# A change to a kernel

A Trainium2 kernel in raw Bass for eight cores. Each change is traced through the code before it is run; then its result is given, and at the end why.

## The inputs

From the reference program:

~~~python
D_MODEL = 1024
BATCH = 4
SEQ = 8192
DEPTH = 1
DEC_BATCH = 8
DEC_SEQ = 32
PAST_LEN = 4096
CHUNK = 64
D_MIX = D_MODEL
M_HEADS = 4
M_DIM = (D_MIX // 2) // M_HEADS
A_HEADS = 8
A_KV_HEADS = 2
A_GROUP = A_HEADS // A_KV_HEADS
A_DIM = (D_MIX // 2) // A_HEADS
WINDOW = 128
WIN_CHUNKS = WINDOW // CHUNK
D_FF = 4 * D_MODEL
EPS = 1e-6
M_W = M_HEADS * M_DIM
A_QW = A_HEADS * A_DIM
A_KW = A_KV_HEADS * A_DIM
SPLITS = (M_W, M_W, M_W, M_W, M_HEADS, M_HEADS, A_QW, A_KW, A_KW)
N_IN = sum(SPLITS)
def setup_inputs(seed: int = 0) -> dict:
    key = jax.random.key(seed)
    ks = jax.random.split(key, 24)
    f32 = jnp.float32
    wb = min(WINDOW, PAST_LEN)
    def nrm(k, shape, scale):
        return jax.random.normal(k, shape, f32) * scale
    b_i = nrm(ks[13], (DEPTH, M_HEADS), 0.1)
    b_f = jnp.linspace(3.0, 6.0, M_HEADS, dtype=f32)[None, :] + nrm(ks[14], (DEPTH, M_HEADS), 0.1)
    return {
        'x_prompt': nrm(ks[0], (BATCH, SEQ, D_MODEL), 1.0),
        'x_sample': nrm(ks[1], (DEC_BATCH, DEC_SEQ, D_MODEL), 1.0),
        'c_prompt': nrm(ks[2], (BATCH, D_MODEL), 1.0),
        'c_sample': nrm(ks[3], (DEC_BATCH, D_MODEL), 1.0),
        'cache_swa_k': nrm(ks[4], (DEPTH, DEC_BATCH, wb, A_KV_HEADS, A_DIM), 1.0),
        'cache_swa_v': nrm(ks[5], (DEPTH, DEC_BATCH, wb, A_KV_HEADS, A_DIM), 1.0),
        'state_mlstm_C': nrm(ks[6], (DEPTH, DEC_BATCH, M_HEADS, M_DIM, M_DIM), 0.1),
        'state_mlstm_n': nrm(ks[7], (DEPTH, DEC_BATCH, M_HEADS, M_DIM), 0.1),
        'state_mlstm_m': nrm(ks[8], (DEPTH, DEC_BATCH, M_HEADS), 1.0),
        'w_ada': nrm(ks[9], (DEPTH, D_MODEL, 6 * D_MODEL), 0.5 * D_MODEL ** -0.5),
        'b_ada': nrm(ks[10], (DEPTH, 6 * D_MODEL), 0.02),
        'g_norm1': 1.0 + nrm(ks[11], (DEPTH, D_MODEL), 0.02),
        'w_in': nrm(ks[12], (DEPTH, D_MODEL, N_IN), D_MODEL ** -0.5),
        'b_gates': jnp.concatenate([b_i, b_f], axis=-1),
        'g_q': 1.0 + nrm(ks[15], (DEPTH, A_DIM), 0.02),
        'g_k': 1.0 + nrm(ks[16], (DEPTH, A_DIM), 0.02),
        'sinks': nrm(ks[17], (DEPTH, A_HEADS), 0.5),
        'g_mlstm_out': 1.0 + nrm(ks[18], (DEPTH, M_HEADS, M_DIM), 0.02),
        'w_out': nrm(ks[19], (DEPTH, D_MIX, D_MODEL), D_MIX ** -0.5),
        'g_norm2': 1.0 + nrm(ks[20], (DEPTH, D_MODEL), 0.02),
        'w_up': nrm(ks[21], (DEPTH, D_MODEL, D_FF), D_MODEL ** -0.5),
        'w_down': nrm(ks[22], (DEPTH, D_FF, D_MODEL), D_FF ** -0.5),
    }
~~~

## The kernel

This version passes the check below. Parts that the changes do not touch are left out, as marked.

~~~python
import numpy as np
from contextlib import ExitStack
import concourse.bass as bass
import concourse.mybir as mybir
from concourse.bass_utils import run_bass_kernel_spmd
F32 = mybir.dt.float32
BF16 = mybir.dt.bfloat16
AF = mybir.ActivationFunctionType
ALU = mybir.AluOpType
AX = mybir.AxisListType
D = 1024
KC = 8
# ... lines 13 to 21 left out
def build_program(NM, NP):
    nc = bass.Bass("TRN2", target_bir_lowering=False)
    es = ExitStack()
    NPT, NMT = NP // 512, NM // 512
    NBLK = 4 * NMT
# ... lines 27 to 50 left out
    with es:
# ... lines 52 to 93 left out
        vsw = [sb("vsw%d" % i, [128, 2, 65], BF16) for i in range(5)]
# ... lines 95 to 156 left out
        def tensor_program(e):
# ... lines 158 to 257 left out
            def akvg(k):
                e.wait_ge(S("d_hg"), k + 1)
                rel = ("d_kn", 1 if k == 0 else 2) if k in (0, NBLK) else ("a_akv", 3 * (k + 1) + 3)
# ... lines 261 to 270 left out
            def gates_a(k):
                T = Tk(k)
                e.wait_ge(S("a_g"), 2 * k + 2)
                pb = ring(("gt", k), "d_gt", 10 * k + 10)
                e.matmul(pb[0:T, 0:4], lhsT=maskT[0:T, 0:T], rhs=lf[0:T, 0, :], start=True, stop=True)
                e.matmul(pb[0:4, 4:5], lhsT=lf[0:T, 0, :], rhs=ones_f[0:T, 0:1], start=True, stop=True).then_inc(S("p_nf"), 1)
# ... lines 277 to 336 left out
            def pv(k, kv):
# ... lines 338 to 342 left out
                for g in range(4):
                    for ti in range(2):
                        ks, Tb = (prev(k), 128) if ti == 0 else (slot(k), T)
                        i = e.matmul(pa[0:T, g * 65:(g + 1) * 65], lhsT=Pm[2 * kv + ti][0:Tb, g * 128:g * 128 + T], rhs=vsw[ks][0:Tb, kv, :], start=(ti == 0), stop=(ti == 1))
# ... lines 347 to 368 left out
            def ffn(k, x):
                u, groups = ffn_upto(k, x, pos)
                for kind, s in groups:
                    if kind == "up":
                        q = 16 * u + s // 4
                        if s == 0:
                            e.wait_ge(S("d_h2g"), u + 1)
                        if s % 4 == 0:
                            e.wait_ge(S("ld_fs%d" % (q % 2)), 16 * (q // 2 + 1))
                        pb = fring(("up", u, s), "a_re", 32 * u + s + 1)
                        for kc in range(KC):
                            i = e.matmul(pb, lhsT=fs[q % 2][:, kc, (s % 4) * 128:(s % 4 + 1) * 128], rhs=h2T[u % 2][:, kc, :], start=(kc == 0), stop=(kc == KC - 1))
                        i.then_inc(S("p_up"), 1)
                    elif kind == "ups":
                        if s == 0:
                            e.wait_ge(S("d_h2s"), 1)
                        pb = fring(("ups", s), "a_us", s + 1)
                        for m in range(4):
                            for kc in range(KC):
                                i = e.matmul(pb[:, m * TS:(m + 1) * TS], lhsT=fs[s % 2][:, kc, m * 128:(m + 1) * 128], rhs=h2s[:, kc, :], start=(kc == 0), stop=(kc == KC - 1))
                        i.then_inc(S("p_us"), 1)
                    elif kind == "dn":
                        c, g = divmod(s, 4)
                        q = 16 * u + 8 + c
                        if g == 0:
                            e.wait_ge(S("ld_fs%d" % (q % 2)), 16 * (q // 2 + 1))
                            pb = fring(("dn", u, c), "d_y", 8 * u + c + 1)
                        if c == 0:
                            e.wait_ge(S("d_sq"), 32 * u + 8 * g + 8)
                        pb = bank(place[("dn", u, c)])
                        w = fs[q % 2].rearrange("p a b -> p (a b)").rearrange("p (j n) -> p j n", n=128)
                        for j in range(8 * g, 8 * g + 8):
                            i = e.matmul(pb, lhsT=w[:, j, :], rhs=uT[:, j, :], start=(j == 0), stop=(j == 31))
                        if g == 3:
                            i.then_inc(S("p_dn"), 1)
                    else:
                        if s == 0:
                            e.wait_ge(S("d_us"), 8)
                        pb = fring(("dns", s), "d_ys", s + 1)
                        w = fs[s % 2].rearrange("p a b -> p (a b)").rearrange("p (j n) -> p j n", n=128)
                        for j in range(32):
                            i = e.matmul(pb[:, 0:TS], lhsT=w[:, j, :], rhs=uTs[:, j, :], start=(j == 0), stop=(j == 31))
                        i.then_inc(S("p_ds"), 1)
# ... lines 412 to 425 left out
                    if b == 3:
                        pgates_c(t)
                    if t + 1 < NPT:
                        n1(4 * t + 4 + b, 128)
                    if b == 1:
                        pgates_a(t)
                    if b == 2:
                        pgates_b(t)
                for b in range(4):
                    pkv(t, b, C_V, "pv4", "d_vp", "p_vp")
                if t == NPT - 2:
                    for j in range(4, 8):
                        mod(j)
            pstate(NPT - 1)
            tokmm(ring(("pkv", 0), "a_akv", 3), hTp[(NPT - 1) % 2][:, :, 384:512], C_AK, 256, 128).then_inc(S("p_pkv"), 1)
            kt(0, 128)
            kt(1, 128)
            n1(ni(0), TS)
            n1(ni(1), 128)
            akvg(0)
            gates_a(0)
            kt(2, TS)
            gates_b(0)
            gates_c(0)
            ring_state["pool"] = list(range(2, 8))
            ring_state["at"] = 0
            for k in range(NBLK + 6):
                main = k <= NBLK
                if k == 0:
                    e.wait_ge(S("ld_winb"), 16)
                if main:
                    aq(k)
                if 1 <= k <= NBLK + 1:
                    mt(k - 1)
                ffn(k, 1)
                if main:
                    qk(k, C_Q, "q", "a_q", "p_q")
                ffn(k, 2)
                if 1 <= k <= NBLK + 1:
                    if k == 1:
                        e.wait_ge(S("d_wout"), 1)
                    wo(k - 1, 0)
                if main:
                    qk(k, C_K, "k", "a_k", "p_k")
                ffn(k, 3)
                if 1 <= k <= NBLK + 1:
                    wo(k - 1, 1)
                ffn(k, 4)
                if main:
                    vv(k)
                    ffn(k, 5)
                    qtr(k)
                    scores(k)
                    ffn(k, 6)
                    oo(k)
                    ktr(k)
                    ffn(k, 7)
                    lg(k, 0)
                    if k + 2 <= NBLK:
                        n1(ni(k + 2), 128)
                    ffn(k, 8)
                    lg(k, 1)
                    state(k)
                    ffn(k, 9)
                    lg(k, 2)
                    num(k)
                    ffn(k, 10)
                    lg(k, 3)
                ffn(k, 11)
                if k == 0:
                    for j in range(8, 12):
                        mod(j)
                if k == 1:
                    e.wait_ge(S("d_dg"), KC)
                    pp = ring2(("ga1",), "d_fold", 1)
                    for c in range(KC):
                        i = e.matmul(pp[:, c // 4, (c % 4) * 128:(c % 4 + 1) * 128], lhsT=ones_f[:, :], rhs=sq[:, c, :], start=True, stop=True)
                    i.then_inc(S("p_ga1"), 1)
                if k < NBLK:
                    akvg(k + 1)
# ... lines 506 to 517 stand in the diff
                    ffn(k, 15)
                    gates_c(k + 1)
                ffn(k, 16)
        def scalar_program(e):
            last = {"sq": None}
            def act(out, in_, func, sem=None, **kw):
                i = e.activation(out=out, in_=in_, func=func, **kw)
                if sem is not None:
                    i.then_inc(S(sem), 1)
                return i
            def sq_free():
                if last["sq"] is not None:
                    e.wait_ge(S(last["sq"][0]), last["sq"][1])
            def sq1(i_, x, T):
                sq_free()
                act(sq[:, :, 0:T], x, AF.Square, "a_sq1")
                last["sq"] = ("d_r1", i_ + 1)
            def rstd1(i_, T):
                e.wait_ge(S("p_n1"), i_ + 1)
                act(rs1[:, 0:T], bank(place[("n1", i_)])[:, 0:T], AF.Ln, "a_rs1", scale=1.0 / D, bias=EPS)
                e.wait_ge(S("a_rs1"), 2 * i_ + 1)
                act(rs1[:, 0:T], rs1[:, 0:T], AF.Exp, "a_rs1", scale=-0.5)
            def sq2(k):
                T = Tk(k)
                e.wait_ge(S("d_x2"), 2 * k + 2)
                sq_free()
                act(sq[:, :, 0:T], x2v(k), AF.Square, "a_sq2")
                last["sq"] = ("d_r2", k + 1)
            def rstd2(k):
                T = Tk(k)
                e.wait_ge(S("p_n2"), k + 1)
                act(rs2[:, 0:T], bank(place[("n2", k)])[:, 0:T], AF.Ln, "a_rs2", scale=1.0 / D, bias=EPS)
                e.wait_ge(S("a_rs2"), 2 * k + 1)
                act(rs2[:, 0:T], rs2[:, 0:T], AF.Exp, "a_rs2", scale=-0.5)
            def px(t, b):
                return xr[t % 2][:, :, b * 128:(b + 1) * 128]
            def pre_sq(t, b):
                if b == 0:
                    e.wait_ge(S("ld_xr%d" % (t % 2)), 16 * (t // 2 + 1))
                sq1(4 * t + b, px(t, b), 128)
            def pre_pass(t):
                e.wait_ge(S("d_h1"), 4 * t + 4)
                if t == 0:
                    e.wait_ge(S("d_gam"), 1)
                for c in range(KC):
                    i = act(hTp[t % 2][:, c, :], hTp[t % 2][:, c, :], AF.Identity, scale=gam[:, 0, 0, c:c + 1], bias=modT[:, c, 0:1])
                i.then_inc(S("a_hgp"), 1)
            def pre_g(t):
                e.wait_ge(S("d_gtp"), 11 * t + 1)
                act(lf[:, :, :], gz[:, :, 4:8], AF.Exp, "a_gp", scale=-1.0)
                e.wait_ge(S("a_gp"), 2 * t + 1)
                act(lf[:, :, :], lf[:, :, :], AF.Ln, "a_gp", bias=1.0)
            def pre_k(t, b):
                e.wait_ge(S("p_kp4"), 4 * t + b + 1)
                act(Kp4[b], bank(place[("pk", t, b)]), AF.Copy, "a_kp4", scale=KSCALE)
            def pre_e(t):
                e.wait_ge(S("d_gtp"), 11 * t + 11)
                act(E[t % 2][:, :], G[:, :], AF.Exp, "a_ep")
            def akv(k, pkey, sem, n, sl, T):
                e.wait_ge(S(sem), n)
                p = bank(place[pkey])
                act(vsw[sl][0:T, :, 0:64], p[0:T, 128:256].rearrange("p (k d) -> p k d", d=64), AF.Copy, "a_akv")
                e.wait_ge(S("p_kt"), k + 2)
                act(knb[0:T, :, :, :], p[0:T, 0:128].rearrange("p (k d) -> p k d", d=64).unsqueeze(2).to_broadcast([T, 2, 2, 64]), AF.Copy, "a_akv")
                if k == 1:
                    e.wait_ge(S("kv_outs"), 32)
                act(knf[0:T, :], p[0:T, 0:128], AF.Square, "a_akv")
            def krs(k, sl, T):
                e.wait_ge(S("d_kr"), k + 2)
                act(rks[0:T, sl, :], rks[0:T, sl, :], AF.Ln, "a_krs", scale=1.0 / 64, bias=EPS)
                e.wait_ge(S("a_krs"), 2 * k + 3)
                act(rks[0:T, sl, :], rks[0:T, sl, :], AF.Exp, "a_krs", scale=-0.5)
            def kts(j, sl, T):
                e.wait_ge(S("p_kt"), j + 1)
                src = bank(place[("kt", j)]).bitcast(BF16)[:, 0:256].rearrange("p (k t) -> p k t", t=128)[:, :, 0:T]
                if j == 0:
                    act(kTs[sl][:, :, 0:T], src, AF.Copy, "a_kts")
                else:
                    act(kTs[sl][:, :, 0:T], src, AF.Identity, "a_kts", scale=gkp[:, 0:1])
            def gates_ln(k):
                T = Tk(k)
                e.wait_ge(S("d_gt"), 10 * k + 1)
                act(lf[0:T, 0, :], gz[0:T, 0, 4:8], AF.Exp, "a_g", scale=-1.0)
                e.wait_ge(S("a_g"), 2 * k + 1)
                act(lf[0:T, 0, :], lf[0:T, 0, :], AF.Ln, "a_g", bias=1.0)
# ... lines 603 to 670 left out
            def ffn(k, x):
                u, groups = ffn_upto(k, x, pos)
                for kind, s in groups:
                    if kind == "up":
                        e.wait_ge(S("p_up"), 32 * u + s + 1)
                        if u == 0 and s == 0:
                            e.wait_ge(S("st_outs"), 48)
                        act(uT[:, s, :], bank(place[("up", u, s)]), AF.Relu, "a_re")
                    elif kind == "ups":
                        e.wait_ge(S("p_us"), s + 1)
                        act(uTs[:, 4 * s:4 * s + 4, :], bank(place[("ups", s)])[:, 0:4 * TS].rearrange("p (m t) -> p m t", t=TS), AF.Relu, "a_us")
# ... lines 682 to 684 left out
            e.wait_ge(S("ld_ck"), 32)
            act(knb[:, :, :, :], knf[:, :].rearrange("p (k d) -> p k d", d=64).unsqueeze(2).to_broadcast([128, 2, 2, 64]), AF.Copy, "a_ckb")
            for b in range(4):
                pre_sq(0, b)
                rstd1(b, 128)
            pre_pass(0)
            for t in range(NPT):
                nxt = t + 1 < NPT
                pre_g(t)
                for b in range(4):
                    if nxt:
                        pre_sq(t + 1, b)
                    pre_k(t, b)
                    if nxt and b > 0:
                        rstd1(4 * t + 4 + b - 1, 128)
                    if b == 3:
                        pre_e(t)
                if nxt:
                    rstd1(4 * t + 7, 128)
                    pre_pass(t + 1)
            kts(0, 4, 128)
            akv(-1, ("pkv", 0), "p_pkv", 1, 0, 128)
            kts(1, 0, 128)
            krs(-1, 0, 128)
            e.wait_ge(S("ld_xs"), 16)
            sq1(ni(0), x1v(0), TS)
            rstd1(ni(0), TS)
            e.wait_ge(S("ld_xb1"), 16)
            sq1(ni(1), x1v(1), 128)
            rstd1(ni(1), 128)
            e.wait_ge(S("d_gt"), 1)
            akv(0, ("akv", 0), "p_akv", 1, 3, TS)
            gates_ln(0)
            krs(0, 3, TS)
            kts(2, 3, TS)
            gates_e(0)
            for k in range(NBLK + 6):
                main = k <= NBLK
                end = 1 <= k <= NBLK + 1
                if main:
                    cbf(k)
                    aq_sq(k)
                if end:
                    mt(k - 1)
                ffn(k, 1)
                if main:
                    aq_rs(k)
                    qk(k, "q", qT, "p_q", "a_q", 1.0)
                ffn(k, 2)
                if main:
                    qk(k, "k", kT, "p_k", "a_k", KSCALE)
                ffn(k, 3)
                if k + 2 <= NBLK:
                    e.wait_ge(S("ld_xb%d" % (k % 2)), 16 * ((k + 2 + 1) // 2))
                    sq1(ni(k + 2), x1v(k + 2), 128)
                ffn(k, 4)
                ffn(k, 5)
                if end:
                    sq2(k - 1)
                ffn(k, 6)
                if main:
                    gate_exp(k)
                    kp(k)
                ffn(k, 7)
                if main:
                    ex(k, 0)
                if k + 2 <= NBLK:
                    rstd1(ni(k + 2), 128)
                ffn(k, 8)
                if main:
                    gate_sig(k)
                    ex(k, 1)
                ffn(k, 9)
                if main:
                    ex(k, 2)
                    ssq(k)
                ffn(k, 10)
                if main:
                    ex(k, 3)
                    fac(k)
# ... lines 765 to 772 stand in the diff
                ffn(k, 13)
                if k < NBLK:
                    krs(k + 1, slot(k + 1), 128)
                    kts(k + 3, slot(k + 1), 128)
                ffn(k, 14)
                ffn(k, 15)
                if k < NBLK:
                    gates_e(k + 1)
                if k == 1:
                    last["sq"] = ("p_ga1", 1)
                ffn(k, 16)
        def vector_program(e):
            def tt(out, a, b, op, sem=None):
                i = e.tensor_tensor(out=out, in0=a, in1=b, op=op)
                if sem is not None:
                    i.then_inc(S(sem), 1)
            def ts(out, a, s1, op, sem=None, s2=None, op1=None):
                i = e.tensor_scalar(out=out, in0=a, scalar1=s1, scalar2=s2, op0=op) if op1 is None else e.tensor_scalar(out=out, in0=a, scalar1=s1, scalar2=s2, op0=op, op1=op1)
                if sem is not None:
                    i.then_inc(S(sem), 1)
            def stt(out, a, s, b, op0, op1, sem=None):
                i = e.scalar_tensor_tensor(out=out, in0=a, scalar=s, in1=b, op0=op0, op1=op1)
                if sem is not None:
                    i.then_inc(S(sem), 1)
            def cp(out, a, sem=None):
                i = e.tensor_copy(out=out, in_=a)
                if sem is not None:
                    i.then_inc(S(sem), 1)
            def red(out, a, op, sem):
                e.tensor_reduce(out=out, in_=a, axis=AX.X, op=op).then_inc(S(sem), 1)
            def r1(i_, T):
                e.wait_ge(S("a_sq1"), i_ + 1)
                if i_ > 0:
                    e.wait_ge(S("d_h1"), i_)
                red(rs1[:, 0:T], sq[:, :, 0:T].rearrange("p c t -> p t c"), ALU.add, "d_r1")
            def h1(i_, x, dst, T):
                e.wait_ge(S("a_rs1"), 2 * i_ + 2)
                tt(dst, x, rs1[:, 0:T].unsqueeze(1).to_broadcast([128, KC, T]), ALU.mult, "d_h1")
            def mod_add(j):
                e.wait_ge(S("p_mod"), j + 1)
                tt(modT[:, 4 * j:4 * j + 4, :], bank(place[("mod", j)])[:, 0:8].rearrange("p (j r) -> p j r", r=2), badaT[:, 4 * j:4 * j + 4].unsqueeze(2).to_broadcast([128, 4, 2]), ALU.add, "d_mod")
            def gammas(n, gT, sc0):
                for r in range(2):
                    stt(gam[:, n, r, :], modT[:, sc0:sc0 + 8, r], 1.0, gT[:], ALU.add, ALU.mult, "d_gam" if r == 1 else None)
            def px(t, b):
                return xr[t % 2][:, :, b * 128:(b + 1) * 128]
            def pre_h(t, b):
                if b == 0 and t >= 2:
                    e.wait_ge(S("p_vp"), 4 * t - 4)
                h1(4 * t + b, px(t, b), hTp[t % 2][:, :, b * 128:(b + 1) * 128], 128)
            def pre_z(t):
                e.wait_ge(S("p_z"), t + 1)
                tt(gz[:, :, :], bank(place[("z", t)])[:, 0:32].rearrange("p (b g) -> p b g", g=8), bgb[:, :].unsqueeze(1).to_broadcast([128, 4, 8]), ALU.add, "d_gtp")
            def pre_nf(t):
                e.wait_ge(S("p_nfp"), t + 1)
                g0 = pairs[place[("gtp", t)]][:, 0, :]
                cp(A12[:, 16:32], g0[:, 0:16], "d_gtp")
                e.wait_ge(S("d_gtp"), 11 * t + 2)
                tt(A12[:, 0:16].rearrange("p (b h) -> p b h", h=4), gz[:, :, 0:4], A12[:, 16:32].rearrange("p (b h) -> p b h", h=4), ALU.add, "d_gtp")
            def pre_m(t):
                e.wait_ge(S("p_atp"), t + 1)
                pp = pairs[place[("gtp", t)]]
                red(bm[:, :], pp[0:4, 1, :], ALU.max, "d_gtp")
                e.wait_ge(S("d_gtp"), 11 * t + 4)
                tt(M4[:, :], bm[:, :], mu[:, :], ALU.max, "d_gtp")
                e.wait_ge(S("d_gtp"), 11 * t + 5)
                ts(RH[:, 0:4], ident_f[0:4, 0:4], M4[:, 0:1], ALU.mult, "d_gtp")
                ts(RH[:, 4:8], ident_f[0:4, 0:4], mu[:, 0:1], ALU.mult, "d_gtp")
                e.wait_ge(S("d_gtp"), 11 * t + 7)
                tt(mu[:, :], M4[:, :], pp[0:4, 0, 16:17], ALU.subtract, "d_gtp")
            def pre_g(t):
                e.wait_ge(S("p_mbp"), t + 1)
                cp(MB[:, :], pairs[place[("gtp", t)]][:, 0, 256:264], "d_gtp")
                e.wait_ge(S("d_gtp"), 11 * t + 9)
                tt(G[:, 0:16].rearrange("p (b h) -> p b h", h=4), A12[:, 0:16].rearrange("p (b h) -> p b h", h=4), MB[:, 0:4].unsqueeze(1).to_broadcast([128, 4, 4]), ALU.subtract, "d_gtp")
                tt(G[:, 16:20], MB[:, 4:8], MB[:, 0:4], ALU.subtract, "d_gtp")
            def pre_v(t, b):
                if b == 0:
                    e.wait_ge(S("a_ep"), t + 1)
                e.wait_ge(S("p_vp"), 4 * t + b + 1)
# ... lines 853 to 888 left out
            def gates_nf(k):
                T = Tk(k)
                e.wait_ge(S("p_nf"), k + 1)
                g = bank(place[("gt", k)])
                cp(A12[0:T, 4:8], g[0:T, 0:4], "d_gt")
                e.wait_ge(S("d_gt"), 10 * k + 2)
                tt(A12[0:T, 0:4], gz[0:T, 0, 0:4], A12[0:T, 4:8], ALU.add, "d_gt")
# ... lines 896 to 985 left out
            def pvn(k):
                T = Tk(k)
                for kv in range(2):
                    e.wait_ge(S("p_pv"), 2 * k + kv + 1)
                    pav = bank(place[("pv", k, kv)])[0:T, 0:260].rearrange("p (g v) -> p g v", v=65)
                    s3 = st3[0:T, 4 * kv:4 * kv + 4]
                    tt(s3, pav[:, :, 64], esink[0:T, kv * 4:(kv + 1) * 4], ALU.add, "d_pd")
                    e.wait_ge(S("d_pd"), 4 * k + 2 * kv + 1)
                    e.reciprocal(out=s3, in_=s3).then_inc(S("d_pd"), 1)
                    e.wait_ge(S("d_pd"), 4 * k + 2 * kv + 2)
                    tt(mixB[0:T, kv * 256:(kv + 1) * 256].rearrange("p (g d) -> p g d", d=64), pav[:, :, 0:64], s3.unsqueeze(2).to_broadcast([T, 4, 64]), ALU.mult, "d_mw")
# ... lines 997 to 1036 left out
            def ffn(k, x):
                u, groups = ffn_upto(k, x, pos)
                for kind, s in groups:
                    if kind == "up":
                        e.wait_ge(S("a_re"), 32 * u + s + 1)
                        tt(uT[:, s, :], uT[:, s, :], uT[:, s, :], ALU.mult, "d_sq")
                    elif kind == "ups":
                        e.wait_ge(S("a_us"), s + 1)
                        tt(uTs[:, 4 * s:4 * s + 4, :], uTs[:, 4 * s:4 * s + 4, :], uTs[:, 4 * s:4 * s + 4, :], ALU.mult, "d_us")
                    elif kind == "dn" and s % 4 == 3:
                        c = s // 4
                        e.wait_ge(S("p_dn"), 8 * u + c + 1)
                        if u == 0 and c == 0:
                            e.wait_ge(S("d_mod"), 12)
                        if c == 0:
                            e.wait_ge(S("d_x2"), 2 * (4 * u + 4) + 2)
                        xv = xr[u % 2][:, c, :]
                        stt(xv, bank(place[("dn", u, c)]), modT[:, 40 + c, 0:1], xv, ALU.mult, ALU.add, "d_y")
                    elif kind == "dns":
                        e.wait_ge(S("p_ds"), s + 1)
                        stt(xrs[:, s, :], bank(place[("dns", s)])[:, 0:TS], modT[:, 40 + s, 1:2], xrs[:, s, :], ALU.mult, ALU.add, "d_ys")
# ... lines 1058 to 1061 left out
            for i in range(5):
                e.memset(vsw[i][:], 1.0)
# ... lines 1064 to 1074 left out
            cp(vsw[4][:, :, 0:64], vf[:, :].rearrange("p (k d) -> p k d", d=64), "d_vs")
# ... lines 1076 to 1119 left out
            ts(vsw[0][:], vsw[0][:], flag[:, 0:1], ALU.mult, "d_flag")
            r1(ni(0), TS)
            e.wait_ge(S("ld_xs"), 16)
            h1(ni(0), x1v(0), hTk(0), TS)
            hg(0)
            r1(ni(1), 128)
            h1(ni(1), x1v(1), hTk(1), 128)
            hg(1)
            gates_z(0)
            gates_nf(0)
            gates_m(0)
            gates_g(0)
            kr(0, TS, 3)
            kv_keep(0, TS, 3)
            e.wait_ge(S("d_flag"), 3)
            for k in range(NBLK + 6):
                main = k <= NBLK
                end = 1 <= k <= NBLK + 1
                if main:
                    cr(k)
                    aq_red(k)
                ffn(k, 1)
                if main:
                    aq_norm(k)
                ffn(k, 2)
                if end:
                    x2(k - 1, 0)
                ffn(k, 3)
                if end:
                    x2(k - 1, 1)
                ffn(k, 4)
                if main:
                    vprime(k)
                if k + 2 <= NBLK:
                    r1(ni(k + 2), 128)
                ffn(k, 5)
                if main:
                    qts(k)
                    mask(k)
                ffn(k, 6)
                if end:
                    r2(k - 1)
                ffn(k, 7)
                if main:
                    pm(k, 0)
                if k + 2 <= NBLK:
                    e.wait_ge(S("p_o"), k + 1)
                    h1(ni(k + 2), x1v(k + 2), hTk(k + 2), 128)
                ffn(k, 8)
                if main:
                    pm(k, 1)
                    chat(k)
                ffn(k, 9)
                if main:
                    pm(k, 2)
                    den(k)
                ffn(k, 10)
                if main:
                    pm(k, 3)
                    mix(k)
                ffn(k, 11)
                if k == 0:
                    for j in range(8, 12):
                        mod_add(j)
                    e.wait_ge(S("d_mod"), 10)
                    gammas(1, gn2T, 32)
                    e.wait_ge(S("d_chat"), 1)
                    cp(nvec[:], ChatS[:, :, 128], "d_nv")
                    e.wait_ge(S("ld_wout"), 16)
                    for h in range(4):
                        ts(wout[:, h, :], wout[:, h, :], gmo[:, h:h + 1], ALU.mult, "d_wout" if h == 3 else None)
                if k == 1:
                    e.wait_ge(S("d_r2"), 1)
                    e.wait_ge(S("d_ssr"), 2)
                    for c in range(KC):
                        ts(sq[:, c, :], ident_f[:, :], modT[:, 16 + c, 0:1], ALU.mult, "d_dg")
                if k < NBLK:
                    gates_z(k + 1)
                if k + 2 <= NBLK:
                    hg(k + 2)
                if k < NBLK:
                    kr(k + 1, 128, slot(k + 1))
# ... lines 1202 to 1207 stand in the diff
                        e.memset(vsw[0][:, :, 64:65], 1.0)
                if k == 1:
                    e.wait_ge(S("p_ga1"), 1)
                    pp = pairs[place[("ga1",)]]
                    for kc in range(KC):
# ... lines 1213 to 1220 stand in the diff
                ffn(k, 15)
                if k < NBLK:
                    gates_g(k + 1)
                if k + 1 == NBLK:
                    kv_keep(NBLK, 128, slot(NBLK))
                ffn(k, 16)
                if k == NBLK:
                    e.wait_ge(S("st_outs"), 48)
                    e.wait_ge(S("d_chat"), NBLK + 1)
                    cp(nvec[:], Chat[:, :, 128], "d_nv")
        def gpsimd_program(e):
            def load_wa(j):
                if j >= 4:
                    e.wait_ge(S("p_mod"), j - 3)
                e.dma_start(out=wa[j % 4][:], in_=wada_d[j]).then_inc(S("ld_wa%d" % (j % 4)), 16)
            for j in range(4):
                load_wa(j)
            e.dma_start(out=win[:, :, 0:NA], in_=wina_d).then_inc(S("ld_wina"), 16)
            e.dma_start(out=win[:, :, NA:NIN], in_=winb_d).then_inc(S("ld_winb"), 16)
            e.dma_start(out=wout[:], in_=wout_d).then_inc(S("ld_wout"), 16)
            e.dma_start(out=tblA[:], in_=tblA_d).then_inc(S("ld_tbl"), 16)
            e.dma_start(out=tblB[:], in_=tblB_d).then_inc(S("ld_tbl"), 16)
            for j in range(4, 12):
                load_wa(j)
            for i in range(8):
                e.dma_start(out=wup_s[i], in_=wup_d[i]).then_inc(S("scr_u"), 16)
            for i in range(8):
                e.dma_start(out=wdn_s[i], in_=wdn_d[i]).then_inc(S("scr_d"), 16)
            e.dma_start(out=oks_d[0:128 - TS, :], in_=ck_d[TS:128, :]).then_inc(S("cc_out"), 16)
            e.dma_start(out=ovs_d[0:128 - TS, :], in_=cv_d[TS:128, :]).then_inc(S("cc_out"), 16)
            e.wait_ge(S("d_kn"), 1)
            e.dma_start(out=oks_d[128 - TS:128, :], in_=knf[0:TS, :]).then_inc(S("kv_outs"), 16)
            e.dma_start(out=ovs_d[128 - TS:128, :], in_=vf[0:TS, :]).then_inc(S("kv_outs"), 16)
            e.wait_ge(S("d_chat"), 1)
            e.dma_start(out=oCs_d.rearrange("h d v -> d h v"), in_=ChatS[:, :, 0:128]).then_inc(S("st_outs"), 16)
            e.dma_start(out=oms_d, in_=muS[:]).then_inc(S("st_outs"), 16)
            e.wait_ge(S("d_nv"), 1)
            e.dma_start(out=ons_d, in_=nvec[:]).then_inc(S("st_outs"), 16)
            for u in range(NMT):
                if u == NMT - 1:
                    e.wait_ge(S("d_kn"), 2)
                    e.dma_start(out=okp_d, in_=knf[:, :]).then_inc(S("kv_outp"), 16)
                    e.dma_start(out=ovp_d, in_=vf[:, :]).then_inc(S("kv_outp"), 16)
                    e.wait_ge(S("d_nv"), 2)
                    e.dma_start(out=oCp_d.rearrange("h d v -> d h v"), in_=Chat[:, :, 0:128]).then_inc(S("st_outp"), 16)
                    e.dma_start(out=omp_d, in_=mu[:]).then_inc(S("st_outp"), 16)
                    e.dma_start(out=onp_d, in_=nvec[:]).then_inc(S("st_outp"), 16)
                for c in range(KC):
                    e.wait_ge(S("d_y"), 8 * u + c + 1)
                    e.dma_start(out=ym_d[u, c], in_=xr[u % 2][:, c, :]).then_inc(S("st_ya" if c < 4 else "st_yb"), 16)
                    if c == 7 and u == 0:
                        e.wait_ge(S("d_ys"), 8)
                        e.dma_start(out=ys_d, in_=xrs[:]).then_inc(S("st_ys"), 16)
                if u + 2 < NMT:
                    e.wait_ge(S("st_ya"), 64 * (u + 1))
                    e.dma_start(out=xr[u % 2][:, 0:4, :], in_=xm_d[u + 2, :, 0:4, :]).then_inc(S("ld_xm%d" % (u % 2)), 16)
                    e.wait_ge(S("st_yb"), 64 * (u + 1))
                    e.dma_start(out=xr[u % 2][:, 4:8, :], in_=xm_d[u + 2, :, 4:8, :]).then_inc(S("ld_xm%d" % (u % 2)), 16)
            e.wait_ge(S("st_ya"), 64 * NMT)
            e.wait_ge(S("st_yb"), 64 * NMT)
            e.wait_ge(S("st_ys"), 16)
            e.wait_ge(S("cc_out"), 32)
            e.wait_ge(S("kv_outs"), 32)
            e.wait_ge(S("kv_outp"), 32)
            e.wait_ge(S("st_outs"), 48)
            e.wait_ge(S("st_outp"), 48)
        def sync_program(e):
            for dst, src in ((cT, cT_d), (ident_f, ident_d), (maskT, maskT_d), (flag, flag_d), (badaT, badaT_d), (gn1T, gn1T_d), (gn2T, gn2T_d),
                             (bgb, bg_d), (gq8, gq_d), (gkp, gk_d), (gkt, gkt_d), (esink, sinks_d), (gmo, gmo_d), (muS, stm_d), (nvec, stnT_d)):
                e.dma_start(out=dst[:], in_=src).then_inc(S("ld_c"), 16)
            e.dma_start(out=knf[:], in_=ck_d).then_inc(S("ld_ck"), 16)
            e.dma_start(out=vf[:], in_=cv_d).then_inc(S("ld_ck"), 16)
            for t in range(min(2, NPT)):
                e.dma_start(out=xr[t % 2][:], in_=xp_d[t]).then_inc(S("ld_xr%d" % (t % 2)), 16)
            e.dma_start(out=ChatS[:, :, 0:128], in_=stC_d.rearrange("h d v -> d h v")).then_inc(S("ld_st"), 16)
            e.dma_start(out=xrs[:], in_=xs_d).then_inc(S("ld_xs"), 16)
            def load_xb(k):
                if k >= 3:
                    e.wait_ge(S("d_h1"), ni(k - 2) + 1)
                b = (k - 1) % 4
# ... lines 1301 to 1323 left out
            for k in range(NBLK + 6):
                if k + 3 <= NBLK:
# ... lines 1326 to 1439 left out
~~~

## The check

Each version is built for the chip and then run in the instruction-level simulator with its race detector on. The run must end, and the outputs must be finite and agree with the reference within bounds. A version can fail by a data race, a semaphore race, a deadlock, NaN or inf, wrong values, a read of memory that it has not written, or a refusal by the build. The simulator fills memory that was never written with NaN and refuses most reads of bytes that still belong to an earlier tile.

## Change 1, to the kernel above

~~~diff
--- before.py
+++ after.py
@@ -506,12 +506,13 @@
                 if 1 <= k <= NBLK + 1:
                     n2(k - 1)
                 ffn(k, 12)
+                if k < NBLK:
+                    gates_a(k + 1)
                 if main:
                     pv(k, 0)
                     pv(k, 1)
                 ffn(k, 13)
                 if k < NBLK:
-                    gates_a(k + 1)
                     kt(k + 3, 128)
                     ffn(k, 14)
                     gates_b(k + 1)
@@ -765,8 +766,8 @@
                 ffn(k, 11)
                 if k < NBLK:
                     e.wait_ge(S("d_gt"), 10 * (k + 1) + 1)
+                    gates_ln(k + 1)
                     akv(k + 1, ("akv", k + 1), "p_akv", k + 2, slot(k + 1), 128)
-                    gates_ln(k + 1)
                 if end:
                     rstd2(k - 1)
                 ffn(k, 12)
@@ -1202,6 +1203,8 @@
                 if end:
                     h2(k - 1)
                 ffn(k, 12)
+                if k < NBLK:
+                    gates_nf(k + 1)
                 if main:
                     pvn(k)
                     if k == 2:
@@ -1213,8 +1216,6 @@
                         for n in range(2):
                             tt(wout[:, kc, n * 512:(n + 1) * 512], wout[:, kc, n * 512:(n + 1) * 512], pp[:, n, :], ALU.mult, "d_fold" if (kc, n) == (KC - 1, 1) else None)
                 ffn(k, 13)
-                if k < NBLK:
-                    gates_nf(k + 1)
                 ffn(k, 14)
                 if k < NBLK:
                     gates_m(k + 1)
~~~

### Trace

1. The hunks.
 - Tensor: `gates_a(k + 1)` moves from after `ffn(k, 13)` to before `pv(k, 0)`. It touches `lf`, the ring bank of `("gt", k+1)`, `a_g` and `p_nf`, and the ring's allocation order.
 - Scalar: `gates_ln(k + 1)` moves ahead of `akv(k + 1, ...)`. It touches `gz`, `lf` and `a_g`.
 - Vector, first part: `gates_nf(k + 1)` is added before `pvn(k)`. It touches the gt bank, `A12`, `gz` and `d_gt`.
 - Vector, second part: its old place after `ffn(k, 13)` is removed.

2. Scalar: does `gates_ln(k+1)` overwrite `lf` while `gates_a(k)` still reads it? The wait `e.wait_ge(S("d_gt"), 10 * (k + 1) + 1)` stays in front. For k=1 it is 21, so the vector queue has passed `gates_nf(1)`, whose `e.wait_ge(S("p_nf"), k + 1)` needs the matmuls of `gates_a(1)` to be complete. The same count covers the `gz` write. Closed for the printed readers.

3. `akv(k+1)` runs later by two short activations. Its waits are `p_akv` at k+2 and `p_kt` at k+3. At k=1 the latter is 4, met by `kt(3)` in trip 0. The vector engine's `kr(k+1)` depends on `akv`, but `gates_ln` needs only `gates_z`, which precedes `kr`. There is no cycle.

4. Vector: `gates_nf(k+1)` rewrites `A12` before `pvn(k)`. The printed `pvn` uses `st3`, `esink` and `mixB`, not `A12`. The relative order of the `d_gt` increments (z, nf, m, g) is unchanged, so counts such as 10k+2 still mean the same writes. Its producer `gates_a(k+1)` now precedes `pv(k, 0)` on the tensor queue, so the `p_nf` wait in front of `pvn` does not itself need `pv`. At k=2 the memset of `vsw[0][:, :, 64:65]` now follows `gates_nf(3)`. `gates_m(3)` and `gates_g(3)` still follow it on the Vector queue, a strict FIFO by the Trainium skill's PSUM page. `pv`'s own waits are among the omitted lines, so no fault is shown there.

5. Tensor: which bank does each allocation take? From trip 0 the pool is `list(range(2, 8))`, six banks, with `ring_state["at"] = 0`. The body of `ring` is left out. Its signature, with a key, a release semaphore and a count, and the `at` index indicate round robin with a wait for the previous holder's release. Names such as `("ga1",)` with `pairs[...]` show that `ring2` takes two banks.

6. Trip k=1 by hand, after lg(1, 3). `pp = ring2(("ga1",), "d_fold", 1)` takes two banks, say g0 and g1, held until `d_fold` reaches 1. Then `akvg(2)` takes one with release `a_akv`, and `n2(0)` takes one, read as `bank(place[("n2", k)])`. Four banks of the six are used, counting from g0.
 - Before the change: `pv(1,0)` is the fifth, `pv(1,1)` the sixth, and `gt(2)` the seventh, which wraps to g0 and waits for `d_fold`.
 - After the change: `gt(2)` is the fifth, `pv(1,0)` the sixth, and `pv(1,1)` the seventh, which wraps to g0 and must wait for `d_fold >= 1`.

7. Can `d_fold` reach 1 before `pv(1,1)`? The increment sits in the Vector block `if k == 1:`, on the last of the `wout` multiplies, `"d_fold" if (kc, n) == (KC - 1, 1)`. In the Vector queue that block follows `pvn(k)`. For k=1 and kv=1, `pvn` waits `e.wait_ge(S("p_pv"), 2 * k + kv + 1)`, that is 4, and the fourth `p_pv` belongs to `pv(1,1)`. So Tensor waits at `pv(1,1)` for the fold, and Vector waits in `pvn(1)` for `pv(1,1)`. In the old order the wrapped holder was `gt(2)`, issued after both `pv` calls, so the fold could run first.

8. Could the count be off? Alignment skipping in `ring2` would happen before g0 and leave the six-step distance. `ffn` allocates through `fring`, and banks 0 and 1 are outside the pool; its body is omitted. `n2` is omitted, but it has a `place` entry like the other ring users. If `n2` took no ring bank, `pv(1,1)` would be the sixth and would not wrap. That is the remaining doubt.

9. Other trips: k=0 and k>=2 have no ga1 allocation. There gt, pv0 and pv1 use the same three positions permuted, and the gt bank is freed by `gates_g(k+1)` at the end of the trip, fed by `gates_c(k+1)` earlier on the tensor queue. No cycle is shown there.

10. Weighing: the data hazards on `lf`, `gz` and `A12` close. The ring rotation in trip 1 puts `pv(1,1)` on a bank that is freed only after `pvn(1)`, a cycle that holds on every schedule. The forecast is a deadlock in trip k=1, with the omitted `ring` and `n2` bodies as the only reservation.

Verdict before the run: it deadlocks (chance of passing: 12 in 100).

### Result

The version deadlocked.

~~~text
DeadlockException: Deadlock detected!
simulate(): machine quiescent with 5 timeline(s) still parked — deadlock:
  Core 0: PE waits for DVE, DVE waits for PE.
  Core 0: PE is stuck at I-2262 (EventSemaphore, just before kernel.py:346): d_fold (Sem174) is 0 and must be >= 1. DVE I-20255 (TensorTensor, kernel.py:787) would add 1, but comes 22 instructions after I-20233, where DVE is stuck.
  Core 0: DVE is stuck at I-20233 (EventSemaphore, just before kernel.py:787): p_pv (Sem163) is 3 and must be >= 4. PE I-2270 (Matmult, kernel.py:346) would add 1, but comes 8 instructions after I-2262, where PE is stuck; 62 more instructions would add to it.
  Core 0: ACT is stuck at I-16666 (EventSemaphore, just before kernel.py:525): p_kt (Sem127) is 4 and must be >= 5. PE I-2274 (Matmult, kernel.py:269) would add 1, but comes 12 instructions after I-2262, where PE is stuck; 30 more instructions would add to it.
  Core 0: SP is stuck at I-24406 (EventSemaphore, just before kernel.py:1302): d_h1 (Sem194) is 36 and must be >= 37. DVE I-20299 (TensorTensor, kernel.py:787) would add 1, but comes 66 instructions after I-20233, where DVE is stuck; 28 more instructions would add to it.
  Core 0: PL is stuck at I-24188 (EventSemaphore, just before kernel.py:1271): d_y (Sem188) is 0 and must be >= 1. DVE I-20982 (TensorScalarPtr, kernel.py:795) would add 1, but comes 749 instructions after I-20233, where DVE is stuck; 63 more instructions would add to it.
~~~

## Trying a fix

Steps 6 and 7 found it. PE I-2262 is the wait of `pv(1, 1)` for `d_fold` >= 1 (now 0); DVE I-20233 is the wait of `pvn(1)` for `p_pv` >= 4 (now 3). A repair must run the fold, DVE I-20255, before `pvn(1)`.

~~~diff
--- before.py
+++ after.py
@@ -1206,8 +1206,4 @@
                 if k < NBLK:
                     gates_nf(k + 1)
-                if main:
-                    pvn(k)
-                    if k == 2:
-                        e.memset(vsw[0][:, :, 64:65], 1.0)
                 if k == 1:
                     e.wait_ge(S("p_ga1"), 1)
@@ -1216,4 +1212,8 @@
                         for n in range(2):
                             tt(wout[:, kc, n * 512:(n + 1) * 512], wout[:, kc, n * 512:(n + 1) * 512], pp[:, n, :], ALU.mult, "d_fold" if (kc, n) == (KC - 1, 1) else None)
+                if main:
+                    pvn(k)
+                    if k == 2:
+                        e.memset(vsw[0][:, :, 64:65], 1.0)
                 ffn(k, 13)
                 ffn(k, 14)
~~~

The fold needs only `p_ga1`, whose matmuls precede both `pv` calls and follow `wo(0, 0)` and `wo(0, 1)`, the earlier readers of `wout`. `gates_nf(2)` in front of it needs `gates_a(2)`, which likely takes the fifth ring bank and not one of the two `ga1` banks. So `d_fold` can reach 1 before `pvn(1)`. No count changes. The remaining risk is a left-out reader of `A12`, or a later ring wait, that the deadlock hid. Chance of passing: 87 in 100.

The patched version passed the check.

The run passed, so the fold no longer depends on `pv(1, 1)`, and no second fault showed; it was not run on a chip. The patch cures the fault. "A repair must run the fold, DVE I-20255, before `pvn(1)`" is too strong: before its `kv` = 1 wait is enough. In trip 1 `pvn(1)` now queues behind the fold. The fifth ring bank was a guess at left-out lines, marked "likely". That `wo(0, 0)` and `wo(0, 1)` are the earlier readers of `wout` also rests on left-out lines.

## Why change 1 failed

The rule is that a wait cannot depend on an increment queued behind its own dependent. It comes from the code and the message.

In the first kernel the fold also stood after `pvn`, but `gates_a(2)` came after both `pv` calls. So `gt(2)` took the wrapped bank, and the fold could run first.

A chip would hang too: the Trainium skill's page on debugging hangs names unsatisfiable semaphore waits as a cause.

The trace in hindsight. Steps 6 and 7 decided it. The result bears on the doubt of step 8: PE parked inside `pv(1,1)` fits `n2` taking a ring bank. Steps 5, 6 and 8 rested on the unprinted bodies of `ring`, `ring2`, `n2` and `fring`.

Step 9 is false at its upper end: "There gt, pv0 and pv1 use the same three positions permuted". `gates_a(k + 1)` stands under `if k < NBLK`, so trip NBLK has only the two `pv` holders, and later trips have none of the three. Step 3 lists the waits of `akv(k+1)` as `p_akv` and `p_kt`, which is incomplete for trip 0: there `akv(1)` also waits for `kv_outs` at 32.

To carry over. When a change moves a bank allocation in a rotating ring across others, recount which holder each later allocation wraps onto, in every trip, and above all in those with a one-off or a missing allocation. Then check that the wrapped holder's release is not queued behind a wait for work that itself needs the new allocation.
